# A change to a kernel

A Trainium2 kernel in Tile for eight cores. Each change is traced through the code before it is run; then its result is given, and at the end why.

## The inputs

From the reference program:

~~~python
D_MODEL = 1024
BATCH = 1
SEQ = 1024
DEPTH = 1
GRID_W = 64
CTX_LEN = 256
FF_HALF = 2816
F_GROUPS = 4
F_GROUP_DIM = 128
F_WIDTH = F_GROUPS * F_GROUP_DIM
M_HEADS = 4
M_HEAD_DIM = 256
M_WIDTH = M_HEADS * M_HEAD_DIM
CONV_K = 3
CHUNK = 128
N_ADA = 9
EPS = 1e-6
COL_F = 0
COL_Q = COL_F + F_WIDTH
COL_K = COL_Q + M_WIDTH
COL_V = COL_K + M_WIDTH
COL_O = COL_V + M_WIDTH
COL_GATES = COL_O + M_WIDTH
COL_BR = COL_GATES + 4 * M_HEADS
IN_WIDTH = COL_BR + 2 * D_MODEL
kernel_name = "hybrid_fourier_mlstm_dit_layer"
_drawn_inputs = setup_float32
def setup_float32(seed: int = 0) -> dict:
    key = jax.random.key(0)
    ks = jax.random.split(key, 20)
    nrm = lambda k, shape, s: jax.random.normal(k, shape, jnp.float32) * s
    D = D_MODEL
    b_in = nrm(ks[10], (DEPTH, IN_WIDTH), 0.02)
    f_bias = jnp.linspace(3.0, 6.0, M_HEADS, dtype=jnp.float32)
    b_in = b_in.at[:, COL_GATES + M_HEADS:COL_GATES + 2 * M_HEADS].add(f_bias)
    b_in = b_in.at[:, COL_GATES + 3 * M_HEADS:COL_GATES + 4 * M_HEADS].add(f_bias)
    return {
        "x": nrm(ks[0], (BATCH, SEQ, D), 1.0),
        "c": nrm(ks[1], (BATCH, D), 1.0),
        "ctx": nrm(ks[2], (BATCH, CTX_LEN, D), 1.0),
        "c_ctx": nrm(ks[3], (D,), 1.0),
        "w_ada": nrm(ks[4], (DEPTH, D, N_ADA * D), D ** -0.5),
        "b_ada": nrm(ks[5], (DEPTH, N_ADA * D), 0.02),
        "norm_g": 1.0 + nrm(ks[6], (DEPTH, 6, D), 0.05),
        "w13_a": nrm(ks[7], (DEPTH, D, 2 * FF_HALF), D ** -0.5),
        "w2_a": nrm(ks[8], (DEPTH, FF_HALF, D), FF_HALF ** -0.5),
        "w_in": nrm(ks[9], (DEPTH, D, IN_WIDTH), D ** -0.5),
        "b_in": b_in,
        "conv_w": nrm(ks[11], (DEPTH, CONV_K, 2 * M_WIDTH), CONV_K ** -0.5),
        "conv_b": nrm(ks[12], (DEPTH, 2 * M_WIDTH), 0.02),
        "head_g": 1.0 + nrm(ks[13], (DEPTH, M_WIDTH), 0.05),
        "w_four": nrm(ks[14], (DEPTH, F_WIDTH, D), F_WIDTH ** -0.5),
        "w_mproj": nrm(ks[15], (DEPTH, M_WIDTH, D), M_WIDTH ** -0.5),
        "w_out": nrm(ks[16], (DEPTH, D, D), D ** -0.5),
        "w13_b": nrm(ks[17], (DEPTH, D, 2 * FF_HALF), D ** -0.5),
        "w2_b": nrm(ks[18], (DEPTH, FF_HALF, D), FF_HALF ** -0.5),
    }
def setup_float32(seed=0):
    import zlib
    import numpy as np
    out = dict(_drawn_inputs(seed))
    spreads = {}
    factors = {'ctx': 3.633, 'conv_b': 8.0, 'head_g': 3.81}
    for name, (base, spread) in spreads.items():
        noise = np.random.default_rng([zlib.crc32(name.encode()), seed]).standard_normal(out[name].shape)
        drawn = base * np.exp(spread * noise) if base else spread * noise
        out[name] = __import__('jax').numpy.asarray(drawn.astype(out[name].dtype))
    for name, factor in factors.items():
        out[name] = (out[name] * factor).astype(out[name].dtype)
    return out
def setup_inputs():
    return {k: jnp.asarray(v).astype(jnp.bfloat16) for k, v in setup_float32(0).items()}
~~~

## The kernel

This version passes the check below. Parts that the changes do not touch are left out, as marked.

~~~python
import contextlib
import numpy as np
import ml_dtypes
import concourse.bass as bass
from concourse import mybir
from concourse.libnrt import PhysicalAddress, get_dma_mask_from_physical, logical_to_physical_core_id
from concourse.kernels.custom_comms.operand import DstId, remote_transfer
BF = mybir.dt.bfloat16
F32 = mybir.dt.float32
AF = mybir.ActivationFunctionType
AL = mybir.AluOpType
RG = [list(range(8))]
EPS = 1e-6
def input_shard_spec():
    return {}
def _consts():
# ... lines 17 to 20 left out
    cs = np.stack([np.cos(ang), np.sin(ang)]) / np.sqrt(128.0)
# ... lines 22 to 32 left out
    sel3 = np.zeros((84, 20), np.float32)
# ... lines 34 to 39 left out
def _swap(tc, src, dst):
    with tc.collective(replica_groups=RG, shared_outs=[dst], sems=2) as cc:
        pas = cc.remote_sem_update_broadcast(cc.sems[1]).ins
        for arm in tc.SwitchCoreId([mybir.EngineType.Pool], n=512):
            pd = _phys(arm, (arm.logical % 8) ^ 1)
            free = get_dma_mask_from_physical(arm.pa.phys, pd)
            pa = PhysicalAddress.from_phys(pd)
# ... lines 47 to 51 left out
def kernel(tc, ins, outs):
    nc = tc.nc
    V, S, PE, G, SY = nc.vector, nc.scalar, nc.tensor, nc.gpsimd, nc.sync
    pid = nc.partition_id(engines=[mybir.EngineType.SP, mybir.EngineType.Activation, mybir.EngineType.Pool])
    head = pid // 2
    half = pid % 2
    other = head * 2 + 1 - half
    c_identb, c_cs, c_tm, c_f32, c_sel3, c_msk = _consts()
    d_msk = nc.inline_tensor(c_msk, name="c_msk")
    d_identb = nc.inline_tensor(c_identb, name="c_identb")
    d_cs = nc.inline_tensor(c_cs, name="c_cs")
    d_tm = nc.inline_tensor(c_tm, name="c_tm")
    d_sel3 = nc.inline_tensor(c_sel3, name="c_sel3")
    d_f32 = nc.inline_tensor(c_f32, name="c_f32")
    x, ctx, w_in, b_in = ins["x"], ins["ctx"], ins["w_in"], ins["b_in"]
    out = outs[0]
    ds = bass.ds
    with (
        tc.sbuf_pool(name="sm", bufs=1) as sm,
        tc.sbuf_pool(name="big", bufs=1) as big,
        tc.psum_pool(name="ps", bufs=8) as pp,
        contextlib.ExitStack() as es_,
    ):
        def st(name, shape, dt=F32):
            return sm.tile(shape, dt, name=name)
        def bt(name, shape, off, dt=BF):
            return big.tile(shape, dt, name=name, offset=off)
        def bank(name="pb", dt=F32):
            return pp.tile([128, 512] if dt == F32 else [128, 1024], dt, name=name, tag="b")
# ... lines 81 to 84 left out
                V.tensor_copy(o, i)
            else:
                S.copy(o, i)
# ... lines 88 to 94 stand in the diff
        wada = bt("wada", [128, 8, 1152], RC + 31104)
        wa = ins["w_ada"][0, :, :].rearrange("(k p) f -> p k f", p=128)
        xo = bt("xo", [128, 1024], RC + 5120)
        xc = bt("xc", [64, 1024], RC + 7168)
        xp = bt("xp", [128, 1024], RC + 9216)
        S.dma_start(out=crow[0:8, :], in_=ins["c"][0, :].rearrange("(k p) -> k p", p=128))
        S.dma_start(out=crow[8:16, :], in_=ins["c_ctx"][:].rearrange("(k p) -> k p", p=128))
        SY.dma_start(out=wada[:, :, 0:256], in_=wa[:, :, ds(pid * 256, 256)])
        S.dma_start(out=identb[:], in_=d_identb[:, :])
        SY.dma_start(out=xo[:], in_=x[0, ds(pid * 128, 128), :])
# ... lines 105 to 111 stand in the diff
        wv = ins["w13_a"][0, :, :].rearrange("(k p) f -> p k f", p=128)
        def load13(t, v, f0, fn):
            for e in range(2):
                SY.dma_start(out=t[:, :, e, f0:f0 + fn], in_=v[:, :, ds(half * 1408 + e * 2816 + f0, fn)])
        scr = st("scr", [1, 64], BF)
        scrf = st("scrf", [1, 2])
        ng = [0]
        def gate(src):
            if src.dtype == F32:
                SY.dma_start(out=scrf[:], in_=src)
            else:
                SY.dma_start(out=scr[:, ng[0]:ng[0] + 2], in_=src)
                ng[0] += 2
# ... lines 125 to 130 stand in the diff
        G.memset(halfr[:], 0.5)
        epsc = st("epsc", [128, 1])
        G.memset(epsc[:], EPS)
        ssx = st("ssx", [128, 3])
        G.memset(ssx[:], 1.0)
        gpad = st("gpad", [128, 60])
        G.memset(gpad[:], 0.0)
        mm = st("mm", [128, 2, 11])
        G.memset(mm[:], 0.0)
        arw = st("arw", [84, 128], BF)
        G.memset(arw[:], 0.0)
        nhalf = st("nhalf", [128, 4])
        G.memset(nhalf[:], -0.5)
# ... lines 144 to 149 stand in the diff
        PE.transpose(pT[:, 0:16], csil[:], identb[0:16, 0:16])
        cT = st("cT", [128, 2, 8], BF)
        V.tensor_copy(flat(cT), pT[:, 0:16])
        madd = st("madd", [128, 9, 2])
# ... lines 154 to 160 stand in the diff
                    PE.matmul(pm[:, 2 * b:2 * b + 2], lhsT=wada[:, k, (b0 + b) * 128:(b0 + b + 1) * 128], rhs=cT[:, :, k], start=(k == 0), stop=(k == 7))
            V.tensor_copy(madd[:, b0:b0 + nb, :].rearrange("p a b -> p (a b)"), pm[:, 0:2 * nb])
# ... lines 163 to 175 stand in the diff
        def scvec(name, nsc, ng):
            t = st(name, [128, 8, 2])
            V.scalar_tensor_tensor(t[:], mods[:, nsc * 8:nsc * 8 + 8, :], 1.0, gcol(ng).unsqueeze(2).to_broadcast([128, 8, 2]), AL.add, AL.mult)
            return t
        def gatecol(name, nmod, ng, mul):
            t = st(name, [128, 8, 2])
            V.scalar_tensor_tensor(t[:], mods[:, nmod * 8:nmod * 8 + 8, :], mul, gcol(ng).unsqueeze(2).to_broadcast([128, 8, 2]), AL.mult, AL.mult)
            return t
        scA = scvec("scA", 1, 0)
        gate(mods[0:1, 0, 0:2])
        for f0, fn in ((256, 384), (640, 384), (1024, 384)):
            load13(w13, wv, f0, fn)
        w2a = bt("w2a", [128, 11, 1024], RA + 45056)
# ... lines 189 to 242 stand in the diff
            p = bank("pxt", BF)
            for kk in range(nk):
                k = k0 + kk
                pg = p[:, kk * 320 + 64:kk * 320 + 320].rearrange("p (g s t) -> p s g t", g=2, s=2)
                for (t, n, o) in ((xn[0], 128, pg[:, 0]), (xn[1], 64, p[:, kk * 320:kk * 320 + 64]), (xn[2], 128, pg[:, 1])):
                    PE.transpose(o, t[:, k * 128:(k + 1) * 128], identb[0:n, 0:n])
            for kk in range(nk):
                k = k0 + kk
                for (a, b, wh) in ((64, 320, 0), (0, 64, 1)):
                    o, i_ = uT[:, k, a:b], p[:, kk * 320 + a:kk * 320 + b]
                    if (k + wh) % 2:
                        V.tensor_scalar(o, i_, scA[:, k, wh:wh + 1], mods[:, k, wh:wh + 1], AL.mult, AL.add)
                    else:
                        S.activation(o, i_, AF.Identity, bias=mods[:, k, wh:wh + 1], scale=scA[:, k, wh:wh + 1])
        hT = bt("hT", [128, 11, 320], RC + 18944)
        CG = [(0, 192), (192, 128)]
        def ffn_a_tile(g, m):
            c0, n = CG[g]
            pa, pb = bank("pa"), bank("pbb")
# ... lines 262 to 267 stand in the diff
        yRs = [bt("yR0", [128, 1024], RC + 29056), bt("yR1", [128, 1024], RC + 71232)]
        ySs = [bt("yS0", [128, 1024], RC + 27008), bt("yS1", [128, 1024], RC + 69184)]
# ... lines 270 to 276 stand in the diff
                for k in range(8):
                    PE.transpose(p[:, k * 32:(k + 1) * 32], xc[0:32, k * 128:(k + 1) * 128], identb[0:32, 0:32])
                V.tensor_copy(flat(xTc), p[:, 0:256])
        def rowvec_dg(name, col, dgoff):
            dg = bt("dg" + name, [128, 8, 128], dgoff)
            G.tensor_tensor(dg[:], identb[:].unsqueeze(1).to_broadcast([128, 8, 128]), col[:, :, 0:1].to_broadcast([128, 8, 128]), AL.mult)
            return dg
        def rowvec(name, dg, off):
            r = bt(name, [128, 1024], off)
            for j in range(2):
                p = bank("prv")
                PE.matmul(p[:], lhsT=ones[:], rhs=dg[:, 4 * j:4 * j + 4, :].rearrange("p a b -> p (a b)"), start=True, stop=True)
                copy(r[:, j * 512:(j + 1) * 512], p[:])
            return r
# ... lines 291 to 301 left out
        HS = [slice(0, 512), slice(512, 1024)]
        ownp = [[None, None], [None, None]]
        def mm2a(g, j):
            p = bank("py")
            ownp[g][j] = p
            c0 = 64 + 128 * g
            for m in range(10):
                PE.matmul(p[:], lhsT=hT[:, m, c0:c0 + 128], rhs=w2a[:, m, HS[j]], start=(m == 0), stop=False)
            PE.matmul(p[64:128, :], lhsT=hT[:, 10, c0 + 64:c0 + 128], rhs=w2a[:, 10, HS[j]], start=False, stop=True)
            PE.matmul(p[0:64, :], lhsT=hT[:, 10, c0:c0 + 64], rhs=w2a[:, 10, HS[j]], start=False, stop=False)
            copy(ySs[g][64:128, HS[j]], p[64:128, :])
        def mm2a_send(g):
            _swap(tc, ySs[g][64:128, :], yRs[g][0:64, :])
        def mm2a_add(g):
            for j in range(2):
                PE.matmul(ownp[g][j][0:64, :], lhsT=identb[:, 0:64], rhs=yRs[g][:, HS[j]], start=False, stop=True)
# ... lines 318 to 329 stand in the diff
            V.tensor_tensor(yc0[:], yc0[:], yRc[:], AL.add)
            S.activation(sqc[:], yc0[:], AF.Square)
            V.tensor_tensor(yc0[:], yc0[:], colA[:, :, 1:2].to_broadcast([128, 8, 32]), AL.mult)
            V.tensor_tensor(yc0[:], yc0[:], rstd_cols(sqc, 32, 1.0 / 1024), AL.mult)
            V.tensor_tensor(yc0[:], yc0[:], xTc[:], AL.add)
            S.activation(sqc[:], yc0[:], AF.Square)
        def ctx_chain_b():
            V.tensor_tensor(yc0[:], yc0[:], rstd_cols(sqc, 32, 1.0 / 1024), AL.mult)
# ... lines 338 to 346 stand in the diff
            jk = bt("jk" + name, [n, 1024], joff)
# ... lines 348 to 370 stand in the diff
                for kk in range(4):
                    k = 4 * j + kk
                    s_, b_ = sc[:, k, 0:1], mods[:, shi * 8 + k, 0:1]
                    if kk % 2:
# ... lines 375 to 393 stand in the diff
            p = bank("pog")
            for k in range(8):
                PE.matmul(p[0:64, 0:16], lhsT=u2g[g][:, k, :], rhs=wg[:, k, :], start=(k == 0), stop=(k == 7))
            V.tensor_copy(gsnd[g][:], p[0:64, 0:16])
        uLs = [bt(f"uL{g}", [128, 8, 8, 64], RC + 31104 + 8192 * g) for g in range(2)]
        uC = bt("uC", [128, 8, 8, 32], RC + 47488)
        def gather_c():
            with tc.collective(replica_groups=RG, shared_outs=[uC[:]], sems=1) as cc:
                inc = cc.remote_dma_broadcast_einops(uC[:].rearrange("p r k f -> p r (k f)"), flat(u2C), remote_sem=cc.sems[0], repeat="R p f -> S p R f")
                cc.wait_inc(cc.sems[0], inc, acquire=[uC[:]])
        def gather_u(g):
            gd = gall[64 * g:64 * g + 64, :, :]
            with tc.collective(replica_groups=RG, shared_outs=[uLs[g][:], gd], sems=1) as cc:
                i1 = cc.remote_dma_broadcast_einops(gd, gsnd[g][:], remote_sem=cc.sems[0], repeat="R p f -> S p R f")
# ... lines 408 to 437 stand in the diff
        V.tensor_copy(hpc[:], pT3[:, 0:28])
        bg = st("bg", [128, 16])
        V.tensor_scalar(bg[:], hpc[:, 11:27], 0.5, None, AL.mult)
        wg4 = st("wg4", [128, 8, 4], BF)
        G.tensor_copy(wg4[:], wg[:].rearrange("p k (g h) -> p k g h", h=4)[:, :, :, ds(head, 1)].rearrange("p k g o -> p k (g o)"))
        gb4 = st("gb4", [1, 4], BF)
        G.tensor_copy(gb4[:], gbr[:].rearrange("p (g h) -> p g h", h=4)[:, :, ds(head, 1)].rearrange("p g o -> p (g o)"))
        dgc = bt("dgc", [128, 6, 128], RC + 62912)
        G.tensor_tensor(dgc[:], identb[:].unsqueeze(1).to_broadcast([128, 6, 128]), hpc[:, 0:6].unsqueeze(2).to_broadcast([128, 6, 128]), AL.mult)
        pvb = bank("pvb")
# ... lines 448 to 465 stand in the diff
        wo = bt("wo", [128, 8, 1024], RA + 24576)
        Tm = bt("Tm", [128, 8, 1024], RA + 40960)
        tmv = d_tm[ds(half, 1), :, :].rearrange("o (k p) f -> p (o k) f", p=128)
        late = [(Tm, tmv, k) for k in range(0, 8, 2)]
        for (t, nm, n) in ((wf, "w_four", 4), (wm, "w_mproj", 8), (wo, "w_out", 8)):
            late += [(t, ins[nm][0, :, :].rearrange("(k p) f -> p k f", p=128), k) for k in range(0, n, 2)]
        def load_late(n, src):
            for _ in range(n):
                t, v, k = late.pop(0)
                SY.dma_start(out=t[:, k:k + 2, :], in_=v[:, k:k + 2, :])
        sgo = bt("sgo", [128, 1024], RC + 67136)
        sgT = bt("sgT", [128, 16, 128], RC + 69184)
        def proj_o():
            for j in range(2):
# ... lines 480 to 482 left out
                PE.matmul(p[:], lhsT=ones[0:1, :], rhs=brow[0:1, j * 512:(j + 1) * 512], start=False, stop=True)
                S.activation(sgo[:, j * 512:(j + 1) * 512], p[:], AF.Tanh, scale=0.5)
                p = bank("phg")
                PE.matmul(p[:], lhsT=halfr[32:33, :], rhs=brow[32:33, j * 512:(j + 1) * 512], start=True, stop=True)
                V.scalar_tensor_tensor(sgo[:, j * 512:(j + 1) * 512], sgo[:, j * 512:(j + 1) * 512], 1.0, p[:], AL.add, AL.mult)
        def proj_g(j4):
            p = bank("pgg")
            for i in range(4):
                for k in range(8):
                    PE.matmul(p[:, i * 128:(i + 1) * 128], lhsT=wog[:, k, 1024 + (j4 * 4 + i) * 128:1024 + (j4 * 4 + i + 1) * 128], rhs=u2L[:, k, :], start=(k == 0), stop=(k == 7))
# ... lines 493 to 503 stand in the diff
                V.tensor_tensor(gt[:, :, d, lo:lo + n], sv, gb[:, 2 * d:2 * d + 2].unsqueeze(2).to_broadcast([128, 2, n]), AL.add)
        def ctx_gates():
            p = bank("pcg")
            for n in range(2):
                for k in range(8):
                    PE.matmul(p[:, n * 4:n * 4 + 4], lhsT=uCn[:, k, n * 128:(n + 1) * 128], rhs=wg4[:, k, :], start=(k == 0), stop=(k == 7))
            gcx = st("gcx", [128, 2, 4])
            V.tensor_copy(flat(gcx), p[:, 0:8])
            gates_in(gcx, 0, 2)
        def vtok(n0, nn):
            p = bank("pvt", BF)
            for i in range(nn):
                PE.transpose(p[:, i * 128:(i + 1) * 128], vT[:, (n0 + i) * 128:(n0 + i + 1) * 128], identb[:])
# ... lines 517 to 523 stand in the diff
            G.memset(tl[:, w - 1:w], 0.0)
        kO = bt("kO", [128, 1280], RC + 13920)
        qO = bt("qO", [128, 1024], RC + 16480)
        kR = bt("kR", [128, 1280], RC + 18528)
        qR = bt("qR", [128, 1024], RC + 21088)
        def project(c0, g, o, bias, eng):
            p = bank("pj")
            n = 512 if g >= 0 else 256
            for k in range(8):
                PE.matmul(p[:, 0:n], lhsT=wp[:, k, c0:c0 + 128], rhs=uLs[g][:, :, k, :] if g >= 0 else uCn[:, k, :], start=(k == 0), stop=(k == 7))
            i_ = p[:, 0:n]
            if g >= 0:
                i_ = i_.rearrange("p (r t) -> p r t", t=64)
                o = o.rearrange("p (r g t) -> p g r t", g=2, t=64)[:, g]
            if eng == 0:
                V.tensor_scalar(o, i_, bias, None, AL.add)
            else:
                S.activation(o, i_, AF.Identity, bias=bias)
        def conv(qi, src, s0, n, dst):
            p = bank("pcv")
# ... lines 544 to 550 stand in the diff
            for i in range(4):
                PE.matmul(p[:, i * 128:(i + 1) * 128], lhsT=zT[:, (4 * j + i) * 128:(4 * j + i + 1) * 128], rhs=cs[:], start=True, stop=True)
            copy(zt[:, 4 * j:4 * j + 4, :].rearrange("p a b -> p (a b)"), p[:])
        KB, QB, VB, ZB = hpc[:, 9:10], hpc[:, 8:9], hpc[:, 27:28], hpc[:, 10:11]
        def proj_lat(g):
            project(128, g, kp[:, 1:1025], KB, 1)
            project(0, g, qp[:, 1:1025], QB, 0)
        def proj_lat2(g):
            project(256, g, vT[:, 256:1280], VB, 1)
# ... lines 560 to 575 stand in the diff
        G.tensor_copy(gsel[:], gall[:].rearrange("p r (c h) -> p r c h", h=4)[:, :, :, ds(head, 1)].rearrange("p r c o -> p r (c o)"))
        gates_in(gsel, 2, 8)
# ... lines 578 to 586 stand in the diff
            PE.matmul(pbl[:, d * 10:(d + 1) * 10], lhsT=cf32[:, 2 + d, :], rhs=lf[:, d, :], start=True, stop=True)
        PE.matmul(pbl[:, 20:40], lhsT=onesf[:], rhs=flat(lf), start=True, stop=True)
# ... lines 589 to 592 left out
        for d in range(2):
            V.tensor_tensor(gcols[d], gt[:, 0, d, :], bc[:, d * 10:(d + 1) * 10], AL.subtract)
        for j in range(2):
            conv(1, kp, j * 512, 512, kO[:, 256 + j * 512:768 + j * 512])
        _swap(tc, kO[:], kR[:])
        gate(kR[0:1, 0:2])
        load_late(2, None)
        prw = bank("prw")
        PE.matmul(prw[0:20, 0:128], lhsT=gpad[:, 0:20], rhs=identf, start=True, stop=False)
# ... lines 602 to 731 left out
        for i in range(10):
# ... lines 733 to 750 left out
            for d, pc in enumerate(pcs):
# ... lines 752 to 754 left out
            for d, po in enumerate(pos):
                c_ = order[d][i] - 2
                dn = sm.tile([128, 1], F32, name="dn", tag="dn", bufs=4)
                V.scalar_tensor_tensor(dn[:], po[:, 128:129], -1.0, enm[:, d, i:i + 1], AL.mult, AL.max)
                V.tensor_tensor(dn[:], dn[:], po[:, 128:129], AL.max)
                V.reciprocal(dn[:], dn[:])
                if c_ not in seen:
                    seen.add(c_)
                    S.mul(hf[:, c_, :], po[:, 0:128], dn[:, 0:1])
                else:
# ... lines 765 to 771 stand in the diff
            cc.wait_inc(cc.sems[0], inc, acquire=[rh[:]])
        w13b = bt("w13b", [128, 8, 2, 1408], RB)
        wbv = ins["w13_b"][0, :, :].rearrange("(k p) f -> p k f", p=128)
        for (f0, fn) in ((0, 256), (256, 384), (640, 384), (1024, 384)):
            if f0 == 0:
                gate(rh[0:1, 0, 0:2])
            load13(w13b, wbv, f0, fn)
        def stat(name, lhs, kk, rhs):
            ps = []
            for j in range(2):
# ... lines 782 to 786 left out
                ps.append(p)
            return ps
        yT = bt("yT", [128, 8, 128], RC + 18016)
        y2 = bt("y2", [128, 8, 128], RC + 20064)
        for j, p in enumerate(stat("pA", wf, 4, rys)):
            V.scalar_tensor_tensor(yT[:, 4 * j:4 * j + 4, :].rearrange("p a b -> p (a b)"), sgT[:, 4 * j:4 * j + 4, :].rearrange("p a b -> p (a b)"), 1.0, p[:], AL.add, AL.mult)
        ssh = st("ssh", [128, 4])
        rsh = st("rsh", [128, 4])
# ... lines 795 to 797 left out
        for h in range(4):
            hs = slice(h * 256, (h + 1) * 256)
            if h < 2:
# ... lines 801 to 808 stand in the diff
            V.tensor_scalar(hm[:, hs], hm[:, hs], rsh[:, h:h + 1], None, AL.mult)
        hmT = bt("hmT", [128, 8, 128], RC + 15968)
        p = bank("ptr", BF)
        for k in range(8):
            PE.transpose(p[:, k * 128:(k + 1) * 128], hm[:, k * 128:(k + 1) * 128], identb[:])
        V.tensor_copy(hmT[:, 0:4, :].rearrange("p a b -> p (a b)"), p[:, 0:512])
        S.copy(hmT[:, 4:8, :].rearrange("p a b -> p (a b)"), p[:, 512:1024])
        for j, p in enumerate(stat("pB", wm, 8, hmT)):
            sl_ = slice(4 * j, 4 * j + 4)
            V.scalar_tensor_tensor(y2[:, sl_, :].rearrange("p a b -> p (a b)"), sgT[:, 8 + 4 * j:12 + 4 * j, :].rearrange("p a b -> p (a b)"), 1.0, p[:], AL.add, AL.mult)
            V.tensor_tensor(yT[:, sl_, :], yT[:, sl_, :], y2[:, sl_, :], AL.add)
        rvM = rowvec("rvM", rowvec_dg("rvM", colM, RC + 55680), RC + 22112)
# ... lines 821 to 836 left out
        hB = bt("hB", [128, 11, 2, 2, 64], RC + 35200)
# ... lines 838 to 873 left out
        def finish(g):
# ... lines 875 to 877 left out
            og = bt(f"og{g}", [64, 8, 1024], (RA + 8192, RB)[g])
            res = (h2, h2b)[g]
            residual(bown[g], rvB, [res[0:64, a] for a in HS], [ob[:, a] for a in HS], f"F{g}", RC + 53632, RC + 51584, 1.0 / 1024, 64)
# ... lines 881 to 883 left out
            SY.dma_start(out=ov[g * 64:(g + 1) * 64], in_=og[:])
        for m in range(NE, 11):
            mm1b_g(0, m)
        rvB = rowvec("rvB", dgB, RC + 46976)
# ... lines 888 to 890 left out
        for m in range(NE, 8):
            mm1b_g(1, m)
# ... lines 893 to 898 stand in the diff
~~~

## The check

Each version is built for the chip and then run in the instruction-level simulator with its race detector on. The run must end, and the outputs must be finite and agree with the reference within bounds. A version can fail by a data race, a semaphore race, a deadlock, NaN or inf, wrong values, a read of memory that it has not written, or a refusal by the build. The simulator fills memory that was never written with NaN and refuses most reads of bytes that still belong to an earlier tile. Tile gives a tile its slot at its first write; tiles of one tag take their slots in the order in which the code first writes them, while other ready work may be reordered; a deadlock over slots is found when the kernel is built.

## Change 1, to the kernel above

~~~diff
--- before.py
+++ after.py
@@ -88,7 +88,7 @@
         def flat(t):
             return t[:].rearrange("p a b -> p (a b)")
         RA, RB, RC = 0, 67584, 67584 + 57472
-        es_.enter_context(tc.manual_schedule(engines={mybir.EngineType.PE, mybir.EngineType.Pool, mybir.EngineType.SP}))
+        es_.enter_context(tc.manual_schedule(engines={mybir.EngineType.PE, mybir.EngineType.Pool, mybir.EngineType.SP, mybir.EngineType.DVE, mybir.EngineType.Activation}))
         identb = st("identb", [128, 128], BF)
         crow = st("crow", [16, 128], BF)
         prow = st("prow", [120, 128], BF)
@@ -105,7 +105,6 @@
         SY.dma_start(out=xc[0:32, :], in_=ctx[0, ds(pid * 32, 32), :])
         SY.dma_start(out=xc[32:64, :], in_=ctx[0, ds(other * 32, 32), :])
         SY.dma_start(out=xp[:], in_=x[0, ds(other * 128, 128), :])
-        xr1 = bt("xr1", [64, 1024], RC + 11776)
         SY.dma_start(out=prow[0:72, :], in_=ins["b_ada"][0, :].rearrange("(k p) -> k p", p=128))
         SY.dma_start(out=prow[72:120, :], in_=ins["norm_g"][0, :, :].rearrange("n (k p) -> (n k) p", p=128))
         w13 = bt("w13", [128, 8, 2, 1408], RA)
@@ -125,6 +124,8 @@
         load13(w13, wv, 0, 256)
         ones = st("ones", [128, 128], BF)
         G.memset(ones[:], 1.0)
+        warmr = bt("warmr", [128, 512], RC + 27008)
+        G.memset(warmr[:], 0.0)
         onesf = st("onesf", [128, 128])
         G.memset(onesf[:], 1.0)
         halfr = st("halfr", [128, 128], BF)
@@ -144,6 +145,10 @@
         dummy = st("dummy", [128, 1])
         def preload(func, after):
             S.activation(dummy[0:1, :], after, func, bias=epsc[0:1, :], scale=0.0)
+        def warm(n):
+            p = bank("pwarm")
+            for _ in range(n):
+                PE.matmul(p[:], lhsT=ones[:], rhs=warmr[:], start=True, stop=True)
         csil = st("csil", [16, 128], BF)
         S.activation(csil[:], crow[:], AF.Silu)
         pT = bank("pT", BF)
@@ -154,7 +159,7 @@
         mall = st("mall", [128, 72, 2])
         mods = st("mods", [128, 72, 2])
         pcol = st("pcol", [128, 120])
-        def ada(b0, nb, lo, tot):
+        def ada(b0, nb, lo, tot, mid=None):
             pm = bank("pm")
             for b in range(nb):
                 for k in range(8):
@@ -163,13 +168,29 @@
             dst = mall[:, lo:lo + tot, :].rearrange("p (r b) j -> p r (b j)", r=8)
             with tc.collective(replica_groups=RG, shared_outs=[dst], sems=1) as cc:
                 inc = cc.remote_dma_broadcast_einops(dst, madd[:, b0:b0 + nb, :].rearrange("p a b -> p (a b)"), remote_sem=cc.sems[0], repeat="R p f -> S p R f")
+                if mid:
+                    mid()
                 cc.wait_inc(cc.sems[0], inc, acquire=[dst])
         def ada_bias(lo, tot):
             V.tensor_tensor(mods[:, lo:lo + tot, :], mall[:, lo:lo + tot, :], pcol[:, lo:lo + tot].unsqueeze(2).to_broadcast([128, tot, 2]), AL.add)
-        ada(0, 2, 0, 16)
+        rsx = st("rsx", [128, 3])
+        xn = [bt(f"xn{i}", [n, 1024], RC + 56704 + 2048 * i) for i, n in enumerate((128, 64, 128))]
+        def x_stats():
+            for i, (t, n) in enumerate(((xo, 128), (xc, 64), (xp, 128))):
+                if i != 1:
+                    S.activation(xn[i][:], t[:], AF.Square, accum_out=ssx[0:n, i:i + 1])
+                else:
+                    V.scalar_tensor_tensor(xn[i][:], t[:], 1.0, t[:], AL.mult, AL.mult, accum_out=ssx[0:n, i:i + 1])
+            for (a, b) in ((0, 2), (2, 3)):
+                G.tensor_scalar(rsx[:, a:b], ssx[:, a:b], 1.0 / 1024, EPS, AL.mult, AL.add)
+                G.tensor_tensor(rsx[:, a:b], rsx[:, a:b], nhalf[:, 0:b - a], AL.pow)
+            warm(6)
+        ada(0, 2, 0, 16, x_stats)
         pT2 = bank("pT2", BF)
         PE.transpose(pT2[:, 0:120], prow[:], identb[0:120, 0:120])
         V.tensor_copy(pcol[:], pT2[:, 0:120])
+        for i, (t, n) in enumerate(((xo, 128), (xc, 64), (xp, 128))):
+            V.tensor_scalar(xn[i][:], t[:], rsx[0:n, i:i + 1], None, AL.mult)
         ada_bias(0, 16)
         def gcol(n):
             return pcol[:, 72 + n * 8:80 + n * 8]
@@ -189,54 +210,15 @@
         w2v = ins["w2_a"][0, :, :]
         SY.dma_start(out=w2a[:, 0:6, :], in_=w2v[ds(half * 1408, 768), :].rearrange("(k p) f -> p k f", p=128))
         SY.dma_start(out=w2a[:, 6:11, :], in_=w2v[ds(half * 1408 + 768, 640), :].rearrange("(k p) f -> p k f", p=128))
-        SY.dma_start(out=xr1[:], in_=x[0, ds(pid * 128 + 64, 64), :])
-        for a in (256, 704):
-            SY.dma_start(out=wada[:, :, a:a + 448], in_=wa[:, :, ds(pid * 896 + 2048 + a - 256, 448)])
-        wp = bt("wp", [128, 8, 512], RB)
-        wiv = w_in[0, :, :].rearrange("(k p) f -> p k f", p=128)
-        wg = st("wg", [128, 8, 16], BF)
-        SY.dma_start(out=wg[:], in_=wiv[:, :, 4608:4624])
-        hrow = st("hrow", [28, 128], BF)
-        cw = ins["conv_w"][0, :, :]
-        for j, base in enumerate((0, 1024)):
-            SY.dma_start(out=hrow[j * 3:j * 3 + 3, :], in_=cw[:, ds(pid * 128 + base, 128)])
-            SY.dma_start(out=hrow[6 + j:7 + j, :], in_=ins["conv_b"][:, ds(pid * 128 + base, 128)])
-            SY.dma_start(out=hrow[8 + j:9 + j, :], in_=b_in[:, ds(pid * 128 + 512 + base, 128)])
-        SY.dma_start(out=hrow[10:11, :], in_=b_in[:, ds(head * 128, 128)])
-        SY.dma_start(out=hrow[11:27, :], in_=b_in[0, 4624:6672].rearrange("(k p) -> k p", p=128))
-        gbr = st("gbr", [1, 16], BF)
-        SY.dma_start(out=gbr[:], in_=b_in[:, 4608:4624])
-        SY.dma_start(out=hrow[27:28, :], in_=b_in[:, ds(pid * 128 + 2560, 128)])
-        brow = st("brow", [33, 1024], BF)
-        SY.dma_start(out=brow[0:1, :], in_=b_in[:, 3584:4608])
-        SY.dma_start(out=brow[32:33, :], in_=ins["head_g"][:, :])
-        mskb = st("mskb", [128, 2, 128], BF)
-        SY.dma_start(out=mskb[:].rearrange("p a b -> p (a b)"), in_=d_msk[:, :])
         cf32 = st("cf32", [128, 4, 128])
         SY.dma_start(out=cf32[:].rearrange("p a b -> p (a b)"), in_=d_f32[:, :])
         identf, jrev = cf32[:, 0, :], cf32[:, 1, :]
-        sel3 = st("sel3", [84, 20], BF)
-        SY.dma_start(out=sel3[:], in_=d_sel3[:, :])
-        cs = st("cs", [128, 128], BF)
-        SY.dma_start(out=cs[:], in_=d_cs[ds(half, 1), :, :].rearrange("o p f -> p (o f)"))
-        for (o_, base) in ((256, 2560), (128, 1536), (0, 512)):
-            SY.dma_start(out=wp[:, :, o_:o_ + 128], in_=wiv[:, :, ds(pid * 128 + base, 128)])
-        SY.dma_start(out=wp[:, :, 384:512], in_=wiv[:, :, ds(head * 128, 128)])
+        wiv = w_in[0, :, :].rearrange("(k p) f -> p k f", p=128)
+        for a in (256, 704):
+            SY.dma_start(out=wada[:, :, a:a + 448], in_=wa[:, :, ds(pid * 896 + 2048 + a - 256, 448)])
         wog = bt("wog", [128, 8, 3072], RB + 8320)
         def load_og(a):
             SY.dma_start(out=wog[:, :, a:a + 256], in_=wiv[:, :, (3584 + a if a < 1024 else 3600 + a):(3840 + a if a < 1024 else 3856 + a)])
-        rsx = st("rsx", [128, 3])
-        xn = [bt(f"xn{i}", [n, 1024], RC + 56704 + 2048 * i) for i, n in enumerate((128, 64, 128))]
-        for i, (t, n) in enumerate(((xo, 128), (xc, 64), (xp, 128))):
-            if i != 1:
-                S.activation(xn[i][:], t[:], AF.Square, accum_out=ssx[0:n, i:i + 1])
-            else:
-                V.scalar_tensor_tensor(xn[i][:], t[:], 1.0, t[:], AL.mult, AL.mult, accum_out=ssx[0:n, i:i + 1])
-        for (a, b) in ((0, 2), (2, 3)):
-            G.tensor_scalar(rsx[:, a:b], ssx[:, a:b], 1.0 / 1024, EPS, AL.mult, AL.add)
-            G.tensor_tensor(rsx[:, a:b], rsx[:, a:b], nhalf[:, 0:b - a], AL.pow)
-        for i, (t, n) in enumerate(((xo, 128), (xc, 64), (xp, 128))):
-            V.tensor_scalar(xn[i][:], t[:], rsx[0:n, i:i + 1], None, AL.mult)
         uT = bt("uT", [128, 8, 320], RC + 13824)
         for k0 in (0, 3, 6):
             nk = min(3, 8 - k0)
@@ -262,6 +244,9 @@
             for e, p in ((0, pa), (1, pb)):
                 for k in range(8):
                     PE.matmul(p[:, 0:n], lhsT=w13[:, k, e, m * 128:(m + 1) * 128], rhs=uT[:, k, c0:c0 + n], start=(k == 0), stop=(k == 7))
+            return lambda: ffn_a_ev(g, m, pa, pb)
+        def ffn_a_ev(g, m, pa, pb):
+            c0, n = CG[g]
             sl = bt("sl", [128, 320], RC + 49536 + 640 * (m % 2))
             S.activation(sl[:, 0:n], pa[:, 0:n], AF.Silu)
             V.tensor_tensor(hT[:, m, c0:c0 + n], sl[:, 0:n], pb[:, 0:n], AL.mult)
@@ -270,7 +255,7 @@
         for g in range(2):
             G.memset(yRs[g][64:128, :], 0.0)
         for m in range(11):
-            ffn_a_tile(0, m)
+            ffn_a_tile(0, m)()
             if m == 7:
                 xTc = bt("xTc", [128, 8, 32], RC + 11264)
                 p = bank("pxr", BF)
@@ -318,12 +303,15 @@
         def rstd_cols(sq, T, scale):
             p = bank("prs")
             for k in range(8):
-                PE.matmul(p[:, 0:T], lhsT=ones[:], rhs=sq[:, k, :], start=(k == 0), stop=(k == 7))
-            r0 = sm.tile([128, 32], F32, name="rs0", tag="rs0")
-            S.activation(r0[:], p[:, 0:T], AF.Sqrt, bias=epsc[:], scale=scale)
-            r1 = sm.tile([128, 32], F32, name="rs1", tag="rs1")
-            V.reciprocal(r1[:], r0[:])
-            return r1[:].unsqueeze(1).to_broadcast([128, 8, T])
+                PE.matmul(p[0:T, 0:1], lhsT=sq[:, k, :], rhs=ones[:, 0:1], start=(k == 0), stop=(k == 7))
+            r0 = sm.tile([32, 1], F32, name="rs0", tag="rs0")
+            V.tensor_scalar(r0[:], p[0:T, 0:1], scale, EPS, AL.mult, AL.add)
+            G.tensor_tensor(r0[:], r0[:], nhalf[0:T, 0:1], AL.pow)
+            dr = sm.tile([32, 32], F32, name="dr", tag="dr")
+            V.tensor_scalar(dr[:], identf[0:T, 0:T], r0[:, 0:1], None, AL.mult)
+            p = bank("prt")
+            PE.matmul(p[:, 0:T], lhsT=onesf[0:T, :], rhs=dr[:], start=True, stop=True)
+            return p[:, 0:T].unsqueeze(1).to_broadcast([128, 8, T])
         u2C = bt("u2C", [128, 8, 32], RC + 4608)
         sqc = bt("sqc", [128, 8, 32], RC + 65536)
         def ctx_chain_a():
@@ -338,9 +326,9 @@
             V.tensor_tensor(yc0[:], yc0[:], scM[:, :, 1:2].to_broadcast([128, 8, 32]), AL.mult)
             V.tensor_tensor(u2C[:], yc0[:], mods[:, 24:32, 1:2].to_broadcast([128, 8, 32]), AL.add)
         def rsq(o, i, scale):
-            S.activation(o, i, AF.Sqrt, bias=epsc[0:o.shape[0], :], scale=scale)
-            V.reciprocal(o, o)
-        def residual(ps, rv, resid, h, name, yoff, joff, scale, n=128):
+            G.tensor_scalar(o, i, scale, EPS, AL.mult, AL.add)
+            G.tensor_tensor(o, o, nhalf[0:o.shape[0], 0:o.shape[1]], AL.pow)
+        def residual_g(ps, rv, resid, h, name, yoff, joff, scale, n=128):
             ss = st("ss" + name, [n, 2])
             r = st("r" + name, [n, 1])
             yv = bt("yv" + name, [n, 1024], yoff)
@@ -348,23 +336,27 @@
             for j in range(2):
                 S.activation(jk[:, HS[j]], ps[j][0:n, :], AF.Square, accum_out=ss[:, j:j + 1])
                 V.tensor_tensor(yv[:, HS[j]], ps[j][0:n, :], rv[0:n, HS[j]], AL.mult)
-            V.tensor_tensor(r[:], ss[:, 0:1], ss[:, 1:2], AL.add)
+            G.tensor_tensor(r[:], ss[:, 0:1], ss[:, 1:2], AL.add)
             rsq(r[:], r[:], scale)
-            for j in range(2):
-                V.tensor_scalar(yv[:, HS[j]], yv[:, HS[j]], r[:, 0:1], None, AL.mult)
-                V.tensor_tensor(h[j], yv[:, HS[j]], resid[j], AL.add)
-        def norm_t(h, sc, shi, u, name, xoff, joff, n=128):
+            yield
+            for j in range(2):
+                V.scalar_tensor_tensor(h[j], yv[:, HS[j]], r[:, 0:1], resid[j], AL.mult, AL.add)
+                yield
+        def norm_t_g(h, sc, shi, u, name, xoff, joff, n=128):
             ss = st("st" + name, [n, 2])
             r = st("rt" + name, [n, 1])
             xn_ = bt("xn" + name, [n, 1024], xoff)
             jk = bt("jt" + name, [n, 1024], joff)
             for j in range(2):
                 S.activation(jk[:, HS[j]], h[:, HS[j]], AF.Square, accum_out=ss[:, j:j + 1])
-            V.tensor_tensor(r[:], ss[:, 0:1], ss[:, 1:2], AL.add)
+            G.tensor_tensor(r[:], ss[:, 0:1], ss[:, 1:2], AL.add)
             rsq(r[:], r[:], 1.0 / 1024)
+            yield
             p = [bank("pnt", BF), bank("pnt", BF)]
             for j in range(2):
                 V.tensor_scalar(xn_[:, HS[j]], h[:, HS[j]], r[:, 0:1], None, AL.mult)
+            yield
+            for j in range(2):
                 for k in range(4):
                     PE.transpose(p[j][:, k * n:(k + 1) * n], xn_[:, (4 * j + k) * 128:(4 * j + k + 1) * 128], identb[0:n, 0:n])
             for j in range(2):
@@ -375,19 +367,39 @@
                         V.tensor_scalar(u[:, k, :], p[j][:, kk * n:(kk + 1) * n], s_, b_, AL.mult, AL.add)
                     else:
                         S.activation(u[:, k, :], p[j][:, kk * n:(kk + 1) * n], AF.Identity, bias=b_, scale=s_)
+            yield
+        def residual(*a):
+            for _ in residual_g(*a):
+                pass
+        def norm_t(*a):
+            for _ in norm_t_g(*a):
+                pass
+        def interleave(work, chain):
+            ev = None
+            for w in work:
+                e = w()
+                next(chain, None)
+                if ev:
+                    ev()
+                ev = e
+            if ev:
+                ev()
+            for _ in chain:
+                pass
         h1 = bt("h1", [128, 1024], RC)
         u2L = bt("u2L", [128, 8, 128], RC + 2560)
         u2g = [bt(f"u2g{g}", [128, 8, 64], RC + 66048 + 1024 * g) for g in range(2)]
         hls = [None, None]
-        def chain_res(g):
+        def chain_g(g):
             hl_ = bt(f"h1l{g}", [64, 1024], RC + 60800)
-            hls[g] = hl_
             res = (xo, xr1)[g]
-            residual(ownp[g], rvA, [res[0:64, a] for a in HS], [hl_[:, a] for a in HS], f"A{g}", RC + 51584, RC + 53632, 1.0 / 1024, 64)
-            (V, G)[g].tensor_copy(h1[64 * g:64 * g + 64, :], hl_[:])
-        def chain_norm(g):
-            norm_t(hls[g], scM, 3, u2g[g], f"A{g}", RC + 56704, RC + 53632, 64)
+            yield from residual_g(ownp[g], rvA, [res[0:64, a] for a in HS], [hl_[:, a] for a in HS], f"A{g}", RC + 51584, RC + 53632, 1.0 / 1024, 64)
+            yield from norm_t_g(hl_, scM, 3, u2g[g], f"A{g}", RC + 56704, RC + 53632, 64)
+            own_gates(g)
+            gather_u(g)
             G.tensor_copy(u2L[:, :, 64 * g:64 * g + 64], u2g[g][:])
+            V.tensor_copy(h1[64 * g:64 * g + 64, :], hl_[:])
+            yield
         gsnd = [st(f"gsnd{g}", [64, 16]) for g in range(2)]
         gall = st("gall", [128, 8, 16])
         def own_gates(g):
@@ -408,30 +420,64 @@
                 i2 = cc.remote_dma_broadcast_einops(uLs[g][:].rearrange("p r k f -> p r (k f)"), flat(u2g[g]), remote_sem=cc.sems[0], repeat="R p f -> S p R f")
                 cc.wait_inc(cc.sems[0], i1 + i2, acquire=[uLs[g][:], gd])
         mm2a(0, 0)
+        ada(2, 7, 16, 56)
         mm2a(0, 1)
         mm2a_send(0)
-        gate(hT[0:1, 10, 0:2])
-        for a in range(0, 1024, 256):
+        ada_bias(16, 56)
+        gate(mods[0:1, 16, 0:2])
+        wp = bt("wp", [128, 8, 512], RB)
+        wg = st("wg", [128, 8, 16], BF)
+        SY.dma_start(out=wg[:], in_=wiv[:, :, 4608:4624])
+        hrow = st("hrow", [28, 128], BF)
+        cw = ins["conv_w"][0, :, :]
+        for j, base in enumerate((0, 1024)):
+            SY.dma_start(out=hrow[j * 3:j * 3 + 3, :], in_=cw[:, ds(pid * 128 + base, 128)])
+            SY.dma_start(out=hrow[6 + j:7 + j, :], in_=ins["conv_b"][:, ds(pid * 128 + base, 128)])
+            SY.dma_start(out=hrow[8 + j:9 + j, :], in_=b_in[:, ds(pid * 128 + 512 + base, 128)])
+        SY.dma_start(out=hrow[10:11, :], in_=b_in[:, ds(head * 128, 128)])
+        SY.dma_start(out=hrow[11:27, :], in_=b_in[0, 4624:6672].rearrange("(k p) -> k p", p=128))
+        gbr = st("gbr", [1, 16], BF)
+        SY.dma_start(out=gbr[:], in_=b_in[:, 4608:4624])
+        SY.dma_start(out=hrow[27:28, :], in_=b_in[:, ds(pid * 128 + 2560, 128)])
+        brow = st("brow", [33, 1024], BF)
+        SY.dma_start(out=brow[0:1, :], in_=b_in[:, 3584:4608])
+        SY.dma_start(out=brow[32:33, :], in_=ins["head_g"][:, :])
+        mskb = st("mskb", [128, 2, 128], BF)
+        SY.dma_start(out=mskb[:].rearrange("p a b -> p (a b)"), in_=d_msk[:, :])
+        sel3 = st("sel3", [84, 20], BF)
+        SY.dma_start(out=sel3[:], in_=d_sel3[:, :])
+        cs = st("cs", [128, 128], BF)
+        SY.dma_start(out=cs[:], in_=d_cs[ds(half, 1), :, :].rearrange("o p f -> p (o f)"))
+        for (o_, base) in ((256, 2560), (128, 1536), (0, 512)):
+            SY.dma_start(out=wp[:, :, o_:o_ + 128], in_=wiv[:, :, ds(pid * 128 + base, 128)])
+        SY.dma_start(out=wp[:, :, 384:512], in_=wiv[:, :, ds(head * 128, 128)])
+        xr1 = bt("xr1", [64, 1024], RC + 7168)
+        SY.dma_start(out=xr1[:], in_=x[0, ds(pid * 128 + 64, 64), :])
+        for a in (0, 256):
             load_og(a)
-        for m in range(3):
-            ffn_a_tile(1, m)
-        ada(2, 7, 16, 56)
-        ada_bias(16, 56)
         colA = gatecol("colA", 2, 1, 0.5)
         scM = scvec("scM", 4, 2)
+        dgA = bt("dgrvA", [128, 8, 128], RC + 60800)
+        for k in range(8):
+            V.tensor_scalar(dgA[:, k, :], identb[:], colA[:, k, 0:1], None, AL.mult)
         colM = gatecol("colM", 5, 3, 0.5)
         scB = scvec("scB", 7, 4)
         colB = gatecol("colB", 8, 5, 0.5)
-        dgA = rowvec_dg("rvA", colA, RC + 60800)
-        for m in range(3, 6):
-            ffn_a_tile(1, m)
+        t0, t1 = ffn_a_tile(1, 0), ffn_a_tile(1, 1)
+        rvA = rowvec("rvA", dgA, RC + 58752)
+        t0()
+        t2 = ffn_a_tile(1, 2)
+        t1()
         mm2a_add(0)
-        for m in range(6, 8):
-            ffn_a_tile(1, m)
-        rvA = rowvec("rvA", dgA, RC + 58752)
-        for m in range(8, 11):
-            ffn_a_tile(1, m)
-        preload(AF.Sqrt, hT[0:1, 10, 200:201])
+        ch = chain_g(0)
+        next(ch)
+        t3 = ffn_a_tile(1, 3)
+        t2()
+        t3()
+        interleave([lambda m=m: ffn_a_tile(1, m) for m in range(4, 11)], ch)
+        gate(uLs[0][0:1, 0, 0, 0:2])
+        for a in (512, 768):
+            load_og(a)
         hpc = st("hpc", [128, 28])
         pT3 = bank("pT3", BF)
         PE.transpose(pT3[:, 0:28], hrow[:], identb[0:28, 0:28])
@@ -448,18 +494,14 @@
         PE.matmul(pvb[:, 0:4], lhsT=ones[0:1, :], rhs=gb4[:], start=True, stop=True)
         gb = st("gb", [128, 4])
         V.tensor_copy(gb[:], pvb[:, 0:4])
-        chain_res(0)
+        mm2a(1, 0)
         ctx_chain_a()
-        mm2a(1, 0)
-        chain_norm(0)
-        own_gates(0)
-        ctx_chain_b()
-        gather_u(0)
-        gather_c()
         mm2a(1, 1)
         mm2a_send(1)
+        ctx_chain_b()
+        gather_c()
         gate(yRs[1][0:1, 0:2])
-        for a in range(1024, 3072, 256):
+        for a in range(1024, 2048, 256):
             load_og(a)
         wf = bt("wf", [128, 4, 1024], RA)
         wm = bt("wm", [128, 8, 1024], RA + 8192)
@@ -493,11 +535,12 @@
             for i in range(4):
                 S.activation(sgT[:, j4 * 4 + i, :], p[:, i * 128:(i + 1) * 128], AF.Tanh, bias=bg[:, j4 * 4 + i:j4 * 4 + i + 1], scale=0.5)
         uCn = bt("uCn", [128, 8, 256], RC + 13824)
-        V.tensor_copy(uCn[:].rearrange("p k (r q) -> p k r q", q=32), uC[:].rearrange("p r k q -> p k r q"))
+        def uCn_copy():
+            V.tensor_copy(uCn[:].rearrange("p k (r q) -> p k r q", q=32), uC[:].rearrange("p r k q -> p k r q"))
         vx = bt("vx", [128, 10, 129], RC + 28256)
         G.memset(vx[:, :, 128:129], 1.0)
         gt = st("gt", [128, 2, 2, 10])
-        vT = bt("vT", [128, 1280], RC + 5120)
+        vT = bt("vT", [128, 1280], RC + 23136)
         def gates_in(src, lo, n):
             for d in range(2):
                 sv = src[:, :, 2 * d:2 * d + 2].rearrange("p n e -> p e n") if d == 0 else src[:, ::-1, 2:4].rearrange("p n e -> p e n")
@@ -517,7 +560,7 @@
             copy(vx[:, n0:n0 + nn, 0:128], p[:, 0:nn * 128].rearrange("p (a b) -> p a b", b=128))
         kp = bt("kp", [128, 1026], RC + 9216)
         qp = bt("qp", [128, 1026], RC + 11296)
-        kpC = bt("kpC", [128, 258], RC + 13376)
+        kpC = bt("kpC", [128, 258], RC + 5120)
         for tl in (kpC, qp, kp):
             w = tl.shape[1]
             G.memset(tl[:, 0:1], 0.0)
@@ -544,7 +587,7 @@
             for tap in range(3):
                 PE.matmul(p[:, 0:n], lhsT=dgc[:, qi * 3 + tap, :], rhs=src[:, s0 + tap:s0 + tap + n], start=(tap == 0), stop=(tap == 2))
             S.activation(dst, p[:, 0:n], AF.Silu, bias=hpc[:, 6 + qi:7 + qi])
-        zT = bt("zT", [128, 1024], RC + 51584)
+        zT = bt("zT", [128, 1024], RC + 25984)
         zt = bt("zt", [128, 8, 128], RC + 53632)
         def proj_zt(j):
             p = bank("pz2")
@@ -560,16 +603,24 @@
             project(384, g, zT[:], ZB, 0)
         proj_lat(0)
         mm2a_add(1)
-        ctx_gates()
-        project(128, -1, kpC[:, 1:257], KB, 0)
-        project(256, -1, vT[:, 0:256], VB, 0)
-        chain_res(1)
-        conv(1, kpC, 0, 256, kO[:, 0:256])
-        proj_lat2(0)
-        chain_norm(1)
-        own_gates(1)
-        gather_u(1)
+        ch = chain_g(1)
+        next(ch)
+        def c_gates():
+            uCn_copy()
+            ctx_gates()
+        def c_conv():
+            conv(1, kpC, 0, 256, kO[:, 0:256])
+        interleave([
+            lambda: project(256, 0, vT[:, 256:1280], VB, 1),
+            lambda: project(384, 0, zT[:], ZB, 0),
+            c_gates,
+            lambda: project(128, -1, kpC[:, 1:257], KB, 0),
+            lambda: project(256, -1, vT[:, 0:256], VB, 0),
+            c_conv,
+        ], ch)
         gate(uLs[1][0:1, 0, 0, 0:2])
+        for a in range(2048, 3072, 256):
+            load_og(a)
         load_late(4, None)
         proj_o()
         gsel = st("gsel", [128, 8, 4])
@@ -578,9 +629,10 @@
         lf = st("lf", [128, 2, 10])
         sp = st("sp", [128, 2, 10])
         S.activation(sp[:], gt[:, 1, :, :], AF.Abs)
-        S.activation(sp[:], sp[:], AF.Exp, scale=-1.0)
-        S.activation(sp[:], sp[:], AF.Ln, bias=1.0)
-        V.scalar_tensor_tensor(lf[:], gt[:, 1, :, :], 0.0, sp[:], AL.min, AL.subtract)
+        S.activation(sp[:], sp[:], AF.Tanh, scale=0.5)
+        V.tensor_scalar(sp[:], sp[:], 0.5, 0.5, AL.mult, AL.add)
+        S.activation(sp[:], sp[:], AF.Ln)
+        V.scalar_tensor_tensor(lf[:], gt[:, 1, :, :], 0.0, sp[:], AL.min, AL.add)
         proj_lat(1)
         pbl = bank("pbl")
         for d in range(2):
@@ -765,7 +817,6 @@
                     V.scalar_tensor_tensor(hl[:, c_, :], po[:, 0:128], dn[:, 0:1], hf[:, c_, :], AL.mult, AL.add)
         proj_g(2)
         proj_g(3)
-        preload(AF.Sqrt, sgT[0:1, 15, 0:1])
         rh = bt("rh", [128, 8, 128], RC + 51584)
         with tc.collective(replica_groups=RG, shared_outs=[rh[:]], sems=1) as cc:
             inc = cc.remote_dma_broadcast_einops(rh[:], hl[:], remote_sem=cc.sems[0], rearrange="R p S f -> S p R f")
@@ -801,8 +852,7 @@
                 S.activation(hj[:, hs], rhv[:, hs], AF.Square, accum_out=ssh[:, h:h + 1])
             else:
                 V.scalar_tensor_tensor(hj[:, hs], rhv[:, hs], 1.0, rhv[:, hs], AL.mult, AL.mult, accum_out=ssh[:, h:h + 1])
-        S.activation(rsh[:], ssh[:], AF.Sqrt, bias=epsc[:], scale=1.0 / 256)
-        V.reciprocal(rsh[:], rsh[:])
+        rsq(rsh[:], ssh[:], 1.0 / 256)
         V.tensor_tensor(hm[:], rhv, sgo[:], AL.mult)
         for h in range(4):
             hs = slice(h * 256, (h + 1) * 256)
@@ -893,6 +943,5 @@
         finish(0)
         for m in range(8, 11):
             mm1b_g(1, m)
-        preload(AF.Sqrt, hB[0:1, 10, 1, 0, 0:1])
         mm2b(1)
         finish(1)
~~~

### Trace

1. Hunks in order.
- `manual_schedule` also takes DVE and Activation.
- `xr1` moves from RC+11776 to RC+7168 and loads later.
- New: `warmr` (RC+27008, 1024 bytes), `warm`, bank "pwarm".
- `ada` gains `mid`; `x_stats` moves into the first collective.
- Loads of `wp`, `wg`, `hrow`, `brow`, `cs`, `sel3` move behind `gate(mods[0:1, 16, 0:2])`.
- `ffn_a_tile` returns its evacuation.
- `rstd_cols` becomes a column sum, Pool `pow` and a broadcast matmul; new tag "dr".
- `rsq` moves to Pool; residual and norm become generators; `chain_g` and `interleave` are new.
- `ada(2,7,16,56)` and the gathers move earlier; `load_og` is split.
- `vT` goes to RC+23136, `kpC` to RC+5120, `zT` to RC+25984; `uCn_copy` is deferred.
- The log-sigmoid uses Tanh; Sqrt preloads go.

2. In-order DVE and Activation. Program order respects every producer printed before its consumer, so a cycle needs a slot whose release is written later than the claim. Tiles at fixed offsets and the eight banks are the places to test.

3. Does `warmr` collide? It spans RC+27008..28032. `hT` starts at 18944 and takes 11*320*2 = 7040, to 25984. `ySs[0]` spans 27008..29056, first written in `mm2a(0,0)`, long after `warm(6)`. `G.memset(warmr[:], 0.0)` fills all of it before the matmuls, whose [128,512] fp32 output is exactly one bank. Nothing reads "pwarm"; six start=True writes on one queue need no reader for release.

4. `x_stats` inside the collective. `ssx` is memset to 1.0, then columns 0 and 2 are written by Activation and column 1 by DVE. Pool's two `pow` groups come after those writes and before `cc.wait_inc`, so the later `V.tensor_scalar(xn[i]...)` does not depend on the wait. None of the work needs `mall`, so no cycle is formed. `xn` is scratch for Square, then rewritten from `t`.

5. `xr1` at RC+7168 is `xc`'s range, 7168..9216. The last `xc` reader is the transpose at m == 7 of group 0, before the new load; `xr1` is read in `chain_g(1)`. Ends at 9216, where `xp`/`kp` begin.

6. Moved loads. `wg` is first read in `own_gates(0)`, `hrow` in pT3, `gbr` in `gb4`, `brow` in `proj_o`, `wp` in `proj_lat(0)`; each load is written earlier. The gate reads `mods` column 16, produced by `ada_bias(16, 56)` just before. `wada[256:1152]` loads precede `ada(2,7)`. `identf` comes from `cf32`, loaded before any `rstd_cols`. SP's waits all point backwards.

7. Bank count at the tightest place. `ownp[0]` holds 2, `t0` and `t1` hold 4, and rowvec's banks go one at a time with a copy after each: 7, or 8 with both. Then `t0()` frees 2 before `ffn_a_tile(1, 2)`, `t1()` frees 2, and `next(ch)` emits the reads that end `ownp[0]`. Eight suffice.

8. Interleave by hand, g = 0. The chain stands at its first yield. m=4 and 5: the two `scalar_tensor_tensor`; m=6: stats; m=7: `xn_`; m=8: transposes and evacuations (banks: tiles 7 and 8 use 4, "pnt" 2, total 6); m=9: `own_gates`, `gather_u(0)`, copies; m=10: end. The last `ev()` is emitted after the loop, before `mm2a(1, 0)` reads `hT`. `project` returns None and `if ev` handles it.

9. `gather_u(0)` now runs before the last FFN tiles. `uLs[0]` is RC+31104..39296, inside `wada` (to 49536), whose last reader `ada(2,7)` is earlier; the collective names it in `shared_outs`. `sl` sits at 49536..50816, apart from `uLs[0]`. `uC` (47488..51584) does cover `sl`, but `gather_c` follows every FFN evacuation.

10. Is `h1l0` at RC+60800 over a live `dgA`? `dgA` spans 60800..62848; rowvec's matmuls read it before `chain_g(0)` writes. `h1l1` follows the DVE copy out of `h1l0`. `rvA` at 58752..60800 borders `xnA` (56704..58752).

11. `vT` spans 23136..25696, inside old `hT`; first write is in the second interleave, after `mm2a(1,1)`. `qR` ends at 21088+2048 = 23136. `zT` spans 25984..28032: above `hT`, over `ySs[0]`, already sent; `vx` begins at 28256. `kpC` 5120..5636 lies in `xo`, last read in `chain_g(0)`. `kO` (13920..16480) overlaps `uCn` (13824..17920): `c_conv` is the last work, after both ctx projections read `uCn`; `c_gates` writes `uCn` before them, and `uT`'s readers are done.

12. `rstd_cols`. `lhsT=sq[:, k, :]` is [128,32], rhs [128,1], output p[0:32,0:1]: the sum of squares per token. DVE adds EPS from PSUM into SBUF, Pool `pow` touches only SBUF, which respects the Trainium skill's PSUM page (GpSimd has no PSUM access). `dr` is diagonal, and ones[32,128].T @ dr gives rstd[t] on all partitions. It is then the only PSUM input of `V.tensor_tensor`, which that page permits.

13. Shapes for `rsq`: `r` [64,1] against nhalf[0:64,0:1]; `rsh` [128,4] against nhalf[0:128,0:4]. Inputs `ss` and `ssh` are SBUF. `V.tensor_copy(h1[64:128])` from partitions 0..63 has one SBUF input, so the Trainium skill's VectorE page, on two inputs in different quadrants, does not apply.

14. Log-sigmoid: 0.5*tanh(|x|/2)+0.5 = sigmoid(|x|), and Ln gives -ln(1+e^-|x|); adding min(x,0) matches the old subtraction. The argument stays in [0.5, 1], so no inf. For |x| near 6 the term is about -0.0025 with fp32 error near 1e-7.

15. Pool order near the end: `gather_u(0)`, `wg4`, `dgc`, ctx `pow`, swap 1, second ctx `pow`, `gather_c`, group 1. Each Pool operand comes from lines earlier in program order, and every core takes the same sequence. `wog` 2048..3072 load before the printed `proj_g(2)` and `proj_g(3)`. Some later tiles and `yc0`'s offset are left out.

16. Weighing: no printed line yields a fault. The riskiest access is the remote write into `uLs[0]` over `wada` during the FFN; `ada(2,7)` ahead of it and `shared_outs=[uLs[g][:], gd]` close it. A pass is forecast, with leftover risk in unseen offsets under the stricter order.

Verdict before the run: it passes the check (chance of passing: 77 in 100).

### Result

The version passed the check.

## Why change 1 passed

A near version deadlocked:

~~~text
concourse.bass_interp.DeadlockException: Deadlock detected!
Tile zT_2745 (needed by I-2801, InstTensorScalarPtr from kernel.py::582) is waiting for a slot of tag 'offset=176640 bytes=2048 bufs=1 align_bytes=32' of pool 'big' (bufs=1); all of that tag's slots are held by yvA1_2772.
If the tiles on a line above must be live at the same time, raise bufs= for their tag or give some of them another tag.
If tiles on the same bytes must be live at the same time, give one of them other bytes, for example with offset= or a larger ring window.
[cut]
~~~

From that version to this one:

~~~diff
--- before.py
+++ after.py
@@ -561,5 +561,5 @@
         kp = bt("kp", [128, 1026], RC + 9216)
         qp = bt("qp", [128, 1026], RC + 11296)
-        kpC = bt("kpC", [128, 258], RC + 13376)
+        kpC = bt("kpC", [128, 258], RC + 5120)
         for tl in (kpC, qp, kp):
             w = tl.shape[1]
@@ -588,5 +588,5 @@
                 PE.matmul(p[:, 0:n], lhsT=dgc[:, qi * 3 + tap, :], rhs=src[:, s0 + tap:s0 + tap + n], start=(tap == 0), stop=(tap == 2))
             S.activation(dst, p[:, 0:n], AF.Silu, bias=hpc[:, 6 + qi:7 + qi])
-        zT = bt("zT", [128, 1024], RC + 51584)
+        zT = bt("zT", [128, 1024], RC + 25984)
         zt = bt("zt", [128, 8, 128], RC + 53632)
         def proj_zt(j):
~~~

DVE is now in `manual_schedule`, so its instructions keep the written order. In the second `interleave`, `next(ch)` has already written `yvA1` at RC+51584. Trip 1 emits the first `V.scalar_tensor_tensor(h[j], yv[:, HS[j]], ...)`. Trip 2 first runs `project(384, 0, zT[:], ZB, 0)`, whose eng 0 writes `zT` on DVE, and only then the chain's second read of `yvA1`.

In the near version `zT` also sat at RC+51584 (125056 + 51584 = 176640, the message's offset). Its write waits for `yvA1`, whose last read stands behind it on the same queue: the reported deadlock. `bt("zT", [128, 1024], RC + 25984)` moves it to 25984..28032. `hT` ends at 25984, `vx` begins at 28256, and `ySs[0]` was sent long before.

`kpC` is likely a second such cycle, not run alone, since the printed message names only `zT`. At RC+13376 it ended at 13892, 68 bytes into `uCn` (from 13824). Its Pool memset now precedes the deferred `uCn_copy()`, so `uCn` would wait for `c_conv`, the last reader of `kpC`, which itself needs data projected from `uCn`. At RC+5120 `kpC` takes 5120..5636, inside `xo`, last read in `chain_g(0)`.

The rule comes from the message and the check's slot statement: with a tag of one slot (bufs=1, as in the message), a claim ahead of the holder's last read on one ordered queue never gets its slot.

The trace in hindsight. The forecast was right. Step 2 stated the deciding rule, a claim written before the holder's release, and step 11 closed both moved tiles at their new offsets. One clause of step 1 is false, though nothing turns on it: of the gathers only `gather_u(0)` moves earlier, while `gather_c()` now comes after `mm2a_send(1)` instead of before it, as step 15 lists, and `gather_u(1)` still follows `conv(1, kpC, 0, 256, kO[:, 0:256])`. The second interleave was not run by hand trip by trip: the place of `yvA1` between two trips, which makes the new `zT` offset necessary, is missing, and step 16 named `uLs[0]` as the riskiest access instead. Step 15 left later tiles and the offset of `yc0` open as left-out lines; the result settles that they build and run in the simulator, and settles nothing about the chip.

To carry over. When DVE joins the manually ordered engines and a chain is interleaved with other work, check for each tile sharing bytes with a chain tile that its first write is not emitted ahead of that tile's last read on the same queue.
